# A change to a kernel

A Trainium2 kernel in raw Bass. Each change is traced through the code before it is run; then its result is given, and at the end why.

## The inputs

From the reference program:

~~~python
D_MODEL = 1024
BATCH = 1
SEQ = 1024
DEPTH = 1
GRID_W = 64
CTX_LEN = 256
N_MOD = 6
DIFF_HEADS = 4
DIFF_DH = 64
DIFF_VD = 2 * DIFF_DH
ATTN_WIDTH = DIFF_HEADS * DIFF_VD
HY_WIDTH = D_MODEL - ATTN_WIDTH
HY_ORDER = 2
HY_DIRS = 2
HY_EMB_DIM = 33
HY_BANDS = (HY_EMB_DIM - 1) // 2
HY_FILTER_ORDER = 64
HY_DECAY_TARGET = 1e-2
HY_FAST_DECAY_PCT = 0.3
HY_SLOW_DECAY_PCT = 1.5
Q_COLS = DIFF_HEADS * 2 * DIFF_DH
K_COLS = Q_COLS
V_COLS = ATTN_WIDTH
HY_COLS = (HY_ORDER + 1) * HY_WIDTH
IN_COLS = Q_COLS + K_COLS + V_COLS + HY_COLS
MIX_WIDTH = ATTN_WIDTH + HY_WIDTH
D_FF = 2816
SHORT_CONV = 3
ROPE_BASE = 10000.0
QBLOCK = 128
EPS = 1e-6
F32 = jnp.float32
CHUNK = 64
LEFT_CHUNKS = 8
HEAD_DIM = 64
N_HEADS_A = 8
N_HEADS_B = 8
WIDTH_A = N_HEADS_A * HEAD_DIM
WIDTH_B = N_HEADS_B * HEAD_DIM
MAX_REL = 128
N_REL = 2 * MAX_REL + 1
QUERY_BLOCK = 128
CONV_WIDTH = 3
IN_WIDTH = 3 * WIDTH_A + 3 * WIDTH_B + 2 * D_MODEL
_drawn_inputs = setup_inputs
def setup_inputs(seed=0):
    out = dict(first_inputs(seed))
    for name, value in second_inputs(seed + 1).items():
        if name != "x":
            out[name + "_2"] = value
    return out
def setup_inputs(seed=0):
    import zlib
    import numpy as np
    out = dict(_drawn_inputs(seed))
    spreads = {}
    factors = {'b_mod': 3.11,
     'norm_mix': 8.0,
     'norm_ffn': 8.0,
     'lam_q1': 8.0,
     'lam_k1': 8.0,
     'lam_q2': 5.138,
     'lam_k2': 22.221,
     'subln': 8.0,
     'hy_conv_b': 5.324,
     'hy_freq': 8.0,
     'hy_norm': 8.0,
     'ffn_conv_b': 8.0,
     'norm1_g_2': 5.795,
     'q_norm_g_2': 8.0,
     'k_norm_g_2': 8.0,
     'rel_bias_2': 6.343,
     'norm2_g_2': 3.804,
     'ffn_conv_b_2': 7.855}
    for name, (base, spread) in spreads.items():
        noise = np.random.default_rng([zlib.crc32(name.encode()), seed]).standard_normal(out[name].shape)
        drawn = base * np.exp(spread * noise) if base else spread * noise
        out[name] = __import__('jax').numpy.asarray(drawn.astype(out[name].dtype))
    for name, factor in factors.items():
        out[name] = (out[name] * factor).astype(out[name].dtype)
    return out
~~~

## The kernel

This version passes the check below. Parts that the changes do not touch are left out, as marked.

~~~python
from contextlib import ExitStack
import math
import numpy as np
import concourse.bass as bass
from concourse import mybir
F32 = mybir.dt.float32
F32R = mybir.dt.float32r
ALU = mybir.AluOpType
ACT = mybir.ActivationFunctionType
AX = mybir.AxisListType
DFF = 2816
NF = DFF // 128
# ... lines 13 to 21 left out
_o = 0
for _n, _c in SMALL:
    SOFF[_n] = _o
    _o += _c
NSMALL = _o
# ... lines 27 to 32 stand in the diff
        for i in range(8):
            if o == 0 and i >= 6:
                out.append(("wmod", 2 + i))
            out.append((("fcos", "fsin")[i // 4], i % 4))
# ... lines 37 to 48 stand in the diff
    def units(name, order):
        out.extend((name, i, "unit") for i in order)
    def ffn(up, down):
        units(up, range(N_PRE))
        for i in range(NF):
            out.extend([(up, i, "first"), (up, NF + i, "rest" if i < N_PRE else "full")])
        for _ in range(2):
            units(down, DOWN)
    halves = [*range(8), *range(3, 8)]
    units("wout", halves)
    ffn("up", "down")
    for _ in range(2):
        units("proj2", range(32, 40))
    for a, b in P2:
        out.extend([("proj2", a, "first"), ("proj2", b, "full")])
    units("br", range(8))
    units("wout2", halves)
# ... lines 66 to 70 left out
    def mark(self, *key):
        self.count += self.by
        assert self.final or key not in self.value, key
        assert not self.final or self.value[key] == self.count, key
        self.value[key] = self.count
        return self.sem, self.by
    def at(self, *key):
        assert not self.final or key in self.value, key
        return self.sem, self.value.get(key, self.by)
# ... lines 80 to 84 left out
    def then_inc(self, *a):
        return self
# ... lines 87 to 130 left out
class Pieces:
    def __init__(self, sched):
        self.part, self.index, self.pos, self.held_by, self.last_of = [], {}, [], {}, {}
        pos = 0
        for j, (name, i, kind) in enumerate(sched):
# ... lines 136 to 153 left out
PRODUCTS = {"full": ("m1", "m6", "m5", "m7", "m2", "m3", "m4"), "rest": ("m6", "m5", "m7", "m3", "m4")}
def load_weights(k, e, upto):
    while k.next_load < min(upto + 1, len(k.sched)):
        j = k.next_load
        name, i, kind = k.sched[j]
        if j >= N_RAW:
            b = j - N_RAW
            before = k.sched[b][2]
            if before == "whole":
                e.wait_ge(*k.used.get(b, k.nothing))
            elif before == "unit":
                e.wait_ge(*k.low.at(b, None))
            elif before == "first":
                e.wait_ge(*sums_of(k, b + 1).at(b + 1, "s4"))
                if (b + 1, "m2") in k.pieces.index:
                    e.wait_ge(*k.low.at(b + 1, "m2"))
            else:
                e.wait_ge(*k.low.at(b, "m4"))
        e.dma_start(k.RAW[:, j % N_RAW, :], k.A["w_" + name][i]).then_inc(*k.raw[j % N_RAW].mark(j))
        k.next_load += 1
# ... lines 174 to 178 left out
    before = j - 2 if k.sched[j - 2][2] in PRODUCTS else None
# ... lines 180 to 207 left out
def split_high(k, e, upto, done=None):
    if done is None:
        done = k.pieces.last_of.get(upto - 3, -1)
    last = k.pieces.last_of[min(upto, len(k.sched) - 1)]
    while k.next_high <= last:
        p = k.next_high
        j, x = k.pieces.part[p]
        if x is not None and not freed_by(k, p, done):
            return
        k.next_high += 1
        src, there = part_source(k, j, x)
        e.wait_ge(*there)
        for b in k.pieces.before(p):
            e.wait_ge(*k.used.get(b if b[1] else b[0], k.nothing))
        e.activation(part_slot(k, p)[0], src, ACT.Copy).then_inc(*k.high.mark(j, x))
def split_low(k, e, upto, done=None):
    if done is None:
        done = k.pieces.last_of.get(upto - 2, -1)
    last = k.pieces.last_of[min(upto, len(k.sched) - 1)]
    while k.next_low <= last:
        p = k.next_low
        j, x = k.pieces.part[p]
        if x is not None and not freed_by(k, p, done):
            return
        k.next_low += 1
        hi, lo = part_slot(k, p)
        e.wait_ge(*k.high.at(j, x))
        e.tensor_tensor(lo, part_source(k, j, x)[0], hi.bitcast(F32), ALU.subtract).then_inc(*k.low.mark(j, x))
def split_high_by(k, e, part):
# ... lines 237 to 240 left out
    if n > k.next_high:
        split_high(k, e, k.pieces.part[n - 1][0], p)
def split_low_by(k, e, part):
# ... lines 244 to 247 left out
    if n > k.next_low:
        split_low(k, e, k.pieces.part[n - 1][0], p)
def take(k, e, name, i):
    j = k.next_unit
    assert k.sched[j][0:2] == (name, i), (j, k.sched[j], name, i)
    k.next_unit += 1
    if k.sched[j][2] == "whole":
        e.wait_ge(*k.raw[j % N_RAW].at(j))
        return j, k.RAW[:, j % N_RAW, :], None
    e.wait_ge(*k.low.at(j, None))
    return j, *part_slot(k, k.pieces.index[j, None])
# ... lines 259 to 261 left out
def mm3(e, out, lh, ll, rh, rl, first, last):
    e.matmul(out, lh, rh, start=first, stop=False)
    e.matmul(out, lh, rl, start=False, stop=False)
    return e.matmul(out, ll, rh, start=False, stop=last)
def blk(i, n=128):
    return slice(i * n, (i + 1) * n)
def pairs_start():
# ... lines 269 to 275 left out
    return {key: 2 * (n % 3) for n, key in enumerate(order)}
def table(k, n):
    return k.tables[n] if n < 16 else k.tables[15] + n - 15
def pe_start(k, e):
    s, PS, H = k.start, k.PS, k.H
    P = k.pairs_start
    free = {b: [] for b in range(8)}
    def claim(b):
        for x in free[b]:
            e.wait_ge(*x)
# ... lines 286 to 288 left out
    free[6] = [s.act.at("lam")]
# ... lines 290 to 299 left out
        free[b] = [s.dve.at("arg", i, 0)]
    def w(o, mt):
# ... lines 302 to 304 left out
        claim(b)
        claim(b + 1)
# ... lines 307 to 310 left out
        free[b] = free[b + 1] = [s.dve.at("hw", o, mt)]
    def mod(n):
        j, u, _ = take(k, e, "wmod", n)
        e.wait_ge(*s.dve.at("csl", 1))
        for h in range(2):
            if n % 8 == 0:
                claim(6 + h)
            x = e.matmul(PS[0:2, 6 + h, :], k.csl[:, n % 8, :], u[:, blk(h, 512)], start=n % 8 == 0, stop=n % 8 == 7)
        x.then_inc(*s.pe.mark("mod", n))
        k.used[j] = s.pe.at("mod", n)
    def columns(o):
        e.wait_ge(*s.act.at("mod", o))
# ... lines 323 to 326 left out
        free[6], free[7] = [s.act.at("mod", o)], [s.dve.at("modc", o)]
    def transform(o, i):
        part, ft = i // 4, i % 4
        j, uh, ul = take(k, e, ("fcos", "fsin")[part], ft)
        b = P["k", o, i]
        for par in range(2):
            claim(b + par)
            for q in range(4):
                kk = 4 * par + q
                e.wait_ge(*s.dve.at("lo", o, kk))
                x = mm3(e, PS[:, b + par, :], uh[:, blk(kk)], ul[:, blk(kk)], H[:, 0, kk, blk(part, 512)], H[:, 1, kk, blk(part, 512)], q == 0, q == 3)
        x.then_inc(*s.pe.mark("k", o, i))
        k.used[j] = s.pe.at("k", o, i)
        free[b], free[b + 1] = [s.dve.at("ko", o, i, 1)], [s.act.at("ks", o, i)]
    for mt in range(8):
        w(0, mt)
        mod(mt)
    for i in range(8):
        if i >= 6:
            w(1, i - 6)
            mod(2 + i)
# ... lines 348 to 350 left out
    for mt in range(2, 8):
        w(1, mt)
        mod(8 + mt)
    for i in range(8):
        transform(1, i)
        if i == 0:
            e.wait_ge(*s.pool.at("sumx", 7))
            for h in range(2):
                bx = P["rx",] + h
                claim(bx)
# ... lines 361 to 363 left out
            claim(bx)
# ... lines 365 to 370 left out
def act_start(k, e):
    s, PS, H = k.start, k.PS, k.H
# ... lines 373 to 392 left out
    for o in range(2):
        for mt in range(8):
# ... lines 395 to 410 left out
            if mt in (5, 7):
                split_high(k, e, table(k, 8 * o + (mt - 5) // 2))
# ... lines 413 to 415 left out
        for i in range(8):
            n = 8 * o + i
            if i == 1:
                e.wait_ge(*s.pe.at("mod", 8 * o + 7))
                if o:
                    e.wait_ge(*s.pe.at("columns", 0))
                e.activation(k.zf[0:2, :], k.PS[0:2, 6:8, :].rearrange("p a n -> p (a n)"), ACT.Copy).then_inc(*s.act.mark("mod", o))
            if o or i < 6:
                split_high(k, e, table(k, n + 2))
# ... lines 425 to 446 left out
    split_high(k, e, table(k, 18))
# ... lines 448 to 450 left out
def dve_start(k, e):
    s, PS, H = k.start, k.PS, k.H
# ... lines 453 to 517 left out
    for o in range(2):
        for mt in range(8):
# ... lines 520 to 528 left out
            if mt == 6:
                split_low(k, e, table(k, 8 * o))
        low(o, 7)
        split_low(k, e, table(k, 8 * o + 1))
        for i in range(8):
            n = 8 * o + i
            if o or i < 6:
                split_low(k, e, table(k, n + 2))
# ... lines 537 to 542 left out
            for c, op in enumerate((ALU.add, ALU.subtract)):
# ... lines 544 to 573 left out
def sp_start(k, e):
# ... lines 575 to 589 left out
    load_weights(k, e, 3)
# ... lines 591 to 593 left out
def slots_qkv():
    order = [("v", i) for i in range(4)] + [("vc",)]
    for n in range(8):
        order += [("rope", n, 0), ("rope", n, 1)]
        if n >= 4:
            order.append(("kc", n))
    order += [("hy", n) for n in range(12)]
    return {key: (i % 6, order[i - 6] if i >= 6 else None) for i, key in enumerate(order)}
def pairs_qkv():
    order = []
    for n in range(8):
        order.append(("qk", n))
        if n >= 4:
            order.append(("kc", n))
    order += [("hy", n) for n in range(12)]
    first = 19 + 2 + 8
    return {key: 2 * ((first + n) % 3) for n, key in enumerate(order)}
def ev_free(k, e, key):
    before = k.slots_qkv[key][1]
    if before is None:
        return
    if before[0] == "rope" and before[2] == 1:
# ... lines 616 to 618 left out
def pe_qkv(k, e, free):
    s, PS, H, Hc = k.qkv, k.PS, k.H, k.Hc
    P = k.pairs_qkv
    def claim(b):
        for x in free[b]:
            e.wait_ge(*x)
    state = {"sum": 0}
    def mod_sums():
        gr = state["sum"]
        state["sum"] += 1
        e.wait_ge(*s.dve.at("mod", 8 * gr + 7))
        claim(7)
        a = k.macc[gr % 2]
        for q in range(8):
# ... lines 633 to 643 stand in the diff
            for q in range(2):
                kt = 2 * u_ + q
                e.wait_ge(*s.dve.at("x_lo", kt, i // 4))
                if kt == 0:
# ... lines 648 to 685 stand in the diff
            bc = P["kc", n]
            claim(bc)
            for q in range(8):
                x = mm3(e, PS[:, bc, 0:256], uh[:, blk(q)], ul[:, blk(q)], Hc[:, 0, q, :], Hc[:, 1, q, :], q == 0, q == 7)
# ... lines 690 to 713 stand in the diff
    s, PS, H, Hc = k.qkv, k.PS, k.H, k.Hc
    P = k.pairs_qkv
    after(e, *k.start.every())
    for i in range(8):
        for h in range(2):
            e.wait_ge(*s.dve.at("x", i, h))
            e.activation(H[:, 0, i, blk(h, 512)], k.X[:, i, blk(h, 512)], ACT.Identity, bias=k.modx[:, i:i + 1]).then_inc(*s.act.mark("x_hi", i, h))
    after(e, *k.st_ko)
# ... lines 722 to 761 stand in the diff
    after(e, *k.start.every())
    def x_low(i, h):
        e.wait_ge(*s.act.at("x_hi", i, h))
        e.scalar_tensor_tensor(H[:, 1, i, blk(h, 512)], k.X[:, i, blk(h, 512)], k.modx[:, i:i + 1], H[:, 0, i, blk(h, 512)].bitcast(F32),
                               ALU.add, ALU.subtract).then_inc(*s.dve.mark("x_lo", i, h))
    def c_low(i):
        e.wait_ge(*s.act.at("c_hi", i))
        e.scalar_tensor_tensor(Hc[:, 1, i, :], k.xc[:, i, :], k.modc[:, i:i + 1], Hc[:, 0, i, :].bitcast(F32),
# ... lines 770 to 776 left out
            x_low((n - 1) // 2, (n - 1) % 2)
    e.wait_ge(*k.in_ctx.at(1))
    for i in range(9):
        if i < 8:
            x = k.xc[:, i, :]
# ... lines 782 to 791 stand in the diff
        e.tensor_copy(k.ev[:, sl, 0:512], PS[:, i, :]).then_inc(*s.dve.mark("v", i))
    def mod(n):
        j = k.first_rest[n]
        gr, q = n // 8, n % 8
        a = k.macc[gr % 2]
        u = k.RAW[:, j % N_RAW, :]
        c = k.csl[:, q, 0:1]
        e.wait_ge(*k.raw[j % N_RAW].at(j))
        if q == 0:
            if gr >= 2:
                e.wait_ge(*s.pe.at("mod", gr - 2))
            e.tensor_scalar(a, u, c, None, ALU.mult).then_inc(*s.dve.mark("mod", n))
        else:
# ... lines 805 to 816 stand in the diff
        a, b = k.slots_qkv["rope", n, 0][0], k.slots_qkv["rope", n, 1][0]
        e.wait_ge(*k.in_rope.last())
        e.wait_ge(*s.pool.at("rcos", n))
        for h in range(2):
            sl = blk(h, 512)
            e.wait_ge(*s.pe.at("rope", n, h))
            e.tensor_tensor(k.ev[:, a, sl], PS[:, 6, :], k.rope[:, 1, sl], ALU.mult).then_inc(*s.dve.mark("rsin", n, h))
# ... lines 824 to 831 stand in the diff
            sl = k.slots_qkv["kc", n][0]
# ... lines 833 to 859 stand in the diff
    e.wait_ge(*s.dve.at("modx"))
    e.scalar_tensor_tensor(k.gsc[:, 16:24], k.modx[:, 32:40], 1.0, k.small[:, nf:nf + 8], ALU.add, ALU.mult).then_inc(*s.dve.mark("g_ffn"))
def load_head(k, e, h):
    s = h % 2
# ... lines 864 to 868 left out
def pool_qkv(k, e):
    s = k.qkv
    def store(key, dst, src):
        sl = k.slots_qkv[key][0]
        before = k.slots_qkv[key][1]
        if before and not (before[0] == "rope" and before[2] == 1):
# ... lines 875 to 879 left out
    for i in range(0, 8, 2):
        sl = k.slots_qkv["v", i // 2][0]
        e.wait_ge(*s.dve.at("v", i))
        e.wait_ge(*s.act.at("v", i))
        store(("v", i // 2), k.d_v[2 + i:4 + i].rearrange("t p n -> p t n"), k.ev[:, sl, :].rearrange("p (t n) -> p t n", t=2))
    e.wait_ge(*s.dve.at("vc"))
    e.wait_ge(*s.act.at("vc"))
    store(("vc",), k.d_v[0:2].rearrange("t p n -> p t n"), k.ev[:, k.slots_qkv["vc",][0], :].rearrange("p (t n) -> p t n", t=2))
    def rope(n):
        a, b = k.slots_qkv["rope", n, 0][0], k.slots_qkv["rope", n, 1][0]
        e.wait_ge(*k.in_rope.last())
        e.wait_ge(*s.act.at("rope", n))
        ev_free(k, e, ("rope", n, 1))
        e.tensor_tensor(k.ev[:, b, :], k.ev[:, a, :], k.rope[:, 0, :], ALU.mult).then_inc(*s.pool.mark("rcos", n))
        e.wait_ge(*s.dve.at("radd", n))
        store(("rope", n, 0), k.d_q[n] if n < 4 else k.d_k[n - 4][:, 256:1280], k.ev[:, a, :])
    for n in range(8):
        if n:
            rope(n - 1)
        if n >= 4:
            e.wait_ge(*s.dve.at("kc", n))
            store(("kc", n), k.d_k[n - 4][:, 0:256], k.ev[:, k.slots_qkv["kc", n][0], 0:256])
    rope(7)
    for n in range(4):
        e.wait_ge(*k.st_ev[k.slots_qkv["v", n][0]].at("v", n))
    e.wait_ge(*k.st_ev[k.slots_qkv["vc",][0]].at("vc"))
    for n in range(8):
        e.wait_ge(*k.st_ev[k.slots_qkv["rope", n, 0][0]].at("rope", n, 0))
        if n >= 4:
            e.wait_ge(*k.st_ev[k.slots_qkv["kc", n][0]].at("kc", n))
    load_head(k, e, 0)
    load_head(k, e, 1)
    for n in range(12):
# ... lines 913 to 919 stand in the diff
    e.dma_start(k.perm[:, :], k.A["perm"][:, :]).then_inc(*k.in_rope.mark(1))
CHUNKS = [(0, 512), (512, 1024), (1024, 1280)]
def wide(k, m):
    return k.PS[:, 3 * m:3 * m + 3, :].rearrange("p a n -> p (a n)")[:, 0:1280]
# ... lines 924 to 926 left out
def pe_att1(k, e, free):
    s, PS = k.att1, k.PS
    def claim(b):
        for x in free[b]:
            e.wait_ge(*x)
    def scores(j):
        h, t = j // 8, j % 8
        e.wait_ge(*k.in_head[h % 2].at(h, 2))
        for c, (a, b) in enumerate(CHUNKS):
            for m in range(2):
                claim(3 * m + c)
# ... lines 938 to 942 left out
    def turn(j, c):
        claim(6)
# ... lines 945 to 949 left out
        free[6] = [(s.dve if c else s.act).at("turn", j, c)]
    def values_of(g, kbs):
        if kbs[0] == 0:
            claim(7)
# ... lines 954 to 961 left out
    def norms(g):
        claim(7)
# ... lines 964 to 992 left out
def act_att1(k, e):
    s, PS, H = k.att1, k.PS, k.H
    st, E, O, sq = k.st1, k.E1, k.O1t, k.sq1
    after(e, *k.qkv.every())
    for n in range(6, 12):
        e.wait_ge(*k.st_ev[k.slots_qkv["hy", n][0]].at("hy", n))
# ... lines 999 to 1045 left out
def dve_att1(k, e):
    s, PS = k.att1, k.PS
    st, E, fac = k.st1, k.E1, k.fac1
    after(e, *k.qkv.every())
    for n in range(6, 12):
        e.wait_ge(*k.st_ev[k.slots_qkv["hy", n][0]].at("hy", n))
# ... lines 1052 to 1073 left out
        at = blk(g, 2)
# ... lines 1075 to 1092 left out
    s, fac, O, H = k.att1, k.fac1, k.O1t, k.H
# ... lines 1094 to 1109 left out
def mirror_slot(k, c):
    return k.tp[:, c, :] if c < 2 else k.kt[:, c - 2, :]
def pe_hyena(k, e, free):
    s, PS, H, QR = k.hyena, k.PS, k.H, k.QR
    def claim(b):
        for x in free[b]:
            e.wait_ge(*x)
    for o in range(2):
        for c, banks in [(0, range(6)), (1, range(6)), (2, range(6)), (0, (6, 7)), (1, (6, 7)), (2, (6, 7)), (3, range(8))]:
            e.wait_ge(*s.dve.at("plus", o, c))
            e.wait_ge(*(s.pool.at("minus", 0, c) if o == 0 and c < 3 else s.dve.at("minus", o, c)))
            for b in banks:
                claim(b)
# ... lines 1123 to 1129 left out
        for ft in range(8):
            j, uh, ul = take(k, e, "dfwd", ft)
            b = 2 * (ft % 4)
            for pm in range(2):
                claim(b + pm)
                for q in range(4):
                    e.wait_ge(*s.dve.at("p_lo", o, 4 * pm + q))
                    x = mm3(e, PS[:, b + pm, :], uh[:, blk(4 * pm + q)], ul[:, blk(4 * pm + q)],
                            H[:, 0, 4 + q, blk(pm, 512)], H[:, 1, 4 + q, blk(pm, 512)], q == 0, q == 3)
            x.then_inc(*s.pe.mark("fwd", o, ft))
            k.used[j] = s.pe.at("fwd", o, ft)
            free[b] = free[b + 1] = [s.dve.at("kx", o, ft, 3)]
        whole = 5 + o
        for ft in range(whole):
            j, uh, ul = take(k, e, "dinv", ft)
            e.wait_ge(*s.dve.at("q_lo", o, ft))
            for c in range(4):
                for pm in range(2):
                    if ft == 0:
                        claim(2 * c + pm)
                    x = mm3(e, PS[:, 2 * c + pm, :], QR[:, 0, ft, blk(4 * pm + c)], QR[:, 1, ft, blk(4 * pm + c)],
                            uh[:, blk(pm, 512)], ul[:, blk(pm, 512)], ft == 0, False)
            x.then_inc(*s.pe.mark("inv_used", o, ft))
            k.used[j] = s.pe.at("inv_used", o, ft)
        held = {}
        for c in range(4):
# ... lines 1156 to 1158 left out
            for ft, pm in order:
                if ft not in held:
                    held[ft] = take(k, e, "dinv", ft)
                    k.used[held[ft][0]] = s.pe.at("inv", o, 3)
                    e.wait_ge(*s.dve.at("q_lo", o, ft))
                _, uh, ul = held[ft]
                x = mm3(e, PS[:, 2 * c + pm, :], QR[:, 0, ft, blk(4 * pm + c)], QR[:, 1, ft, blk(4 * pm + c)],
                        uh[:, blk(pm, 512)], ul[:, blk(pm, 512)], False, ft == 7)
# ... lines 1167 to 1171 left out
def act_hyena(k, e):
    s, PS, H, QR = k.hyena, k.PS, k.H, k.QR
    after(e, *k.att1.every())
    unit = k.unit_hyena
    for o in range(2):
# ... lines 1177 to 1182 left out
        for ft in range(8):
            split_high(k, e, unit + 3)
# ... lines 1185 to 1188 left out
        for ft in range(8):
            if ft < 5 + o:
                split_high(k, e, unit + 3)
# ... lines 1192 to 1206 left out
        else:
            split_high(k, e, unit + 2)
    split_high(k, e, unit + 2)
# ... lines 1210 to 1215 left out
def dve_hyena(k, e):
    s, PS, H, QR = k.hyena, k.PS, k.H, k.QR
    z, tp, kt = k.z, k.tp, k.kt
    after(e, *k.att1.every())
    unit = k.unit_hyena
# ... lines 1221 to 1228 left out
    for o in range(2):
# ... lines 1230 to 1237 left out
        for ft in range(8):
            split_low(k, e, unit + 2)
# ... lines 1240 to 1242 left out
            kr, ki = kt[:, q, 0:512], kt[:, q, 512:1024]
# ... lines 1244 to 1257 left out
        for ft in range(8):
            if ft < 6 + o:
                split_low(k, e, unit + 2)
# ... lines 1261 to 1278 left out
        split_low(k, e, unit)
# ... lines 1280 to 1282 left out
    split_low(k, e, unit + 2)
# ... lines 1284 to 1297 left out
def pool_hyena(k, e):
    s = k.hyena
    z, tp, kt, H = k.z, k.tp, k.kt, k.H
    after(e, *k.att1.every())
    def load_k(o, ft):
        q = ft % 2
        e.wait_ge(*(s.pool.at("q", o, ft - 2, 1) if ft >= 2 else s.pe.at("turn", o, 2) if ft == 0 else s.pe.at("turn", o, 3, 7)))
        e.dma_start(kt[:, q, :], k.d_K[8 * o + ft]).then_inc(*k.in_kt[q].mark("k", o, ft))
# ... lines 1306 to 1308 left out
    for o in range(2):
        load_k(o, 0)
        for ft in range(8):
# ... lines 1312 to 1314 left out
            kr, ki = kt[:, q, 0:512], kt[:, q, 512:1024]
# ... lines 1316 to 1329 left out
def sp_hyena(k, e):
    load_weights(k, e, k.unit_hyena + 3)
    for n in range(4):
        e.wait_ge(*k.st_ev[k.slots_qkv["hy", n][0]].at("hy", n))
# ... lines 1334 to 1337 left out
class Half:
    def __init__(self, s, units, x_src, gate, tok, begun, first, gcol, shcol):
        self.s, self.units, self.x_src, self.gate = s, units, x_src, gate
# ... lines 1341 to 1343 left out
        self.unit = [n for n, _ in both] + list(range(3, 13))
    def starts(self, t):
        return self.unit[t] not in self.unit[:t]
    def ends(self, t):
        return self.unit[t] not in self.unit[t + 1:]
def res(k, i, h):
    return k.HTf[:, 2 - h, i // 4, i % 4, :]
def pe_halves(k, e, O, free):
    s, PS, H = O.s, k.PS, k.H
    def claim(b):
        for x in free[b]:
            e.wait_ge(*x)
    def part(t, u, k0, k1):
        h = O.seq[t][1]
        for q in range(k0, k1):
            for w in O.tok(q, h):
                e.wait_ge(*w)
            if q == 0:
                claim(t % 6)
            x = mm3(e, PS[:, t % 6, :], u[0][:, blk(q)], u[1][:, blk(q)], H[:, 0, q, blk(h, 512)], H[:, 1, q, blk(h, 512)], q == 0, q == 7)
        return x
    held = {}
    for n in range(O.begun):
        j, *u = take(k, e, O.units, n)
        held[n] = j, u
        for h in range(2):
            part(O.seq.index((n, h)), u, 0, 4)
        if n == 0:
            claim(6)
# ... lines 1373 to 1378 left out
        elif n == 1:
            e.wait_ge(*k.hyena.dve.at("norm_inv"))
            for h in range(2):
                claim(6 + h)
# ... lines 1383 to 1386 left out
    for t, (n, h) in enumerate(O.seq):
        if O.starts(t) and n not in held or t >= 6:
            j, *u = take(k, e, O.units, n)
            held[n] = j, u
        j, u = held[n]
# ... lines 1392 to 1396 left out
        if O.ends(t):
            k.used[j] = s.pe.at("out", t)
# ... lines 1399 to 1418 left out
def act_halves(k, e, O):
    s, H = O.s, k.H
    for t, (n, h) in enumerate(O.seq):
        if O.starts(t):
            split_high(k, e, O.first + O.unit[t] + 3)
# ... lines 1424 to 1452 left out
def dve_halves(k, e, O):
    s, PS, H = O.s, k.PS, k.H
# ... lines 1455 to 1459 left out
    for t, (n, h) in enumerate(O.seq):
        if O.starts(t):
            split_low(k, e, O.first + O.unit[t] + 2)
# ... lines 1463 to 1483 left out
    split_low(k, e, O.first + 15)
    low(7)
def pool_halves(k, e, O):
    s = O.s
    for t, (n, h) in enumerate(O.seq):
# ... lines 1489 to 1564 left out
DOWN = [NF - 4, NF - 3, NF - 2, NF - 1] + list(range(NF - KEEP))
class Up:
# ... lines 1567 to 1572 left out
    def last_before(self, i, x):
        order = PRODUCTS["rest" if i < N_PRE else "full"]
# ... lines 1575 to 1582 left out
def pe_up(k, e, F, free):
    s, PS, O = F.s, k.PS, F.O
    def product(x, i, w):
# ... lines 1586 to 1588 left out
        free[b] = [up_left(F, x, i)]
        for q in range(4):
            e.wait_ge(*block_ready(O, f, q))
            hi, lo = block(k, f, q)
            y = mm3(e, PS[:, b, :], w[0][:, blk(q)], w[1][:, blk(q)], hi, lo, q == 0, q == 3)
        y.then_inc(*s.pe.mark(x, i))
    held = {}
    def pre1(i):
        j, uh, ul = take(k, e, F.up, i)
        held[i] = j, uh, ul
        product("m1", i, (uh[:, 0:512], ul[:, 0:512]))
    def pre2(i):
        j, uh, ul = held[i]
        product("m2", i, (uh[:, 512:1024], ul[:, 512:1024]))
        k.used[j] = s.pe.at("m2", i)
    pre1(0)
    free = half_sum(k, e, O, free, 1)
    pre1(1)
    free = half_spread(k, e, O, free, 1)
# ... lines 1608 to 1611 left out
    for i in range(NF):
        j = F.pair[i]
        assert k.sched[j][0:2] == (F.up, NF + i) and k.next_unit == j - 1
        k.next_unit += 2
        for x in PRODUCTS[k.sched[j][2]]:
            product(x, i, take_part(k, e, j, x))
            k.used[j, x] = s.pe.at(x, i)
# ... lines 1619 to 1621 left out
def act_up(k, e, F):
    s, PS, O = F.s, k.PS, F.O
# ... lines 1624 to 1679 left out
    split_high(k, e, F.pair[0], k.pieces.index[pre[5]])
# ... lines 1681 to 1702 left out
    s, PS, O = F.s, k.PS, F.O
# ... lines 1704 to 1849 left out
def pe_down(k, e, F, free):
    s, PS = F.s, k.PS
    held = []
    for n in range(2 * NF):
        hf, first, last = n // NF, n % NF == 0, n % NF == NF - 1
        j, uh, ul = take(k, e, F.down, DOWN[n % NF])
# ... lines 1856 to 1870 left out
        k.used[j] = s.pe.at("hs", n)
    for d, dt in enumerate(ORDER):
        for m, (j, uh, ul, hs) in enumerate(held):
            x = mm3(e, PS[:, dt, :], uh[:, blk(dt)], ul[:, blk(dt)], hs[:, 0, :], hs[:, 1, :], False, m == 1)
        x.then_inc(*s.pe.mark("down", 1, d))
        free[dt] = [s.dve.at("x", 1, d)]
        if d == 1 and not F.second:
            free = mid_sum(k, e, F, free, 0)
    for j, _, _, _ in held:
        k.used[j] = s.pe.at("down", 1, 7)
# ... lines 1881 to 1892 left out
    s, PS, dt = F.s, k.PS, ORDER[d]
# ... lines 1894 to 1974 left out
        free[b] = [s.dve.at("fac", h, 2 if w else 1)]
# ... lines 1976 to 1981 left out
    s, PS, r, r1 = k.mid, k.PS, k.RR[:, 0, :], mid_r1(k, h)
# ... lines 1983 to 2044 left out
def pe_values(k, e, F, h, free):
    s, PS, H = k.proj2, k.PS, k.H
    for vs in range(2):
        for u_ in range(4):
            j, uh, ul = take(k, e, "proj2", 32 + 4 * vs + u_)
            for i in range(4 * h, 4 * h + 4):
                b = v_bank(h, vs, i)
                for q in range(2):
                    kt = 2 * u_ + q
                    e.wait_ge(*k.mid.dve.at("lo", kt, h))
# ... lines 2055 to 2058 left out
            x.then_inc(*s.pe.mark("v", h, vs, u_))
# ... lines 2060 to 2119 left out
def dve_mid(k, e, F):
# ... lines 2121 to 2135 left out
    for u in range(8):
        split_low(k, e, k.unit_proj2 + u + 2)
# ... lines 2138 to 2161 left out
    for u in range(8):
        if u < 7:
            split_low(k, e, k.unit_proj2 + 8 + u + 2)
        else:
            split_low(k, e, k.unit_proj2 + 17, k.pieces.last_of[k.unit_proj2 + 14])
# ... lines 2167 to 2184 left out
def slots_proj2():
    order = [("v", vs, i) for h in range(2) for vs in range(2) for i in (2 * h, 2 * h + 1)]
    order += [("n", n) for pair in P2 for n in pair]
    return {key: (i % 6, order[i - 6] if i >= 6 else None) for i, key in enumerate(order)}
def ev2_free(k, e, key):
    before = k.slots_proj2[key][1]
# ... lines 2191 to 2193 left out
    sl, before = k.slots_proj2[key]
# ... lines 2195 to 2209 left out
def pe_proj2(k, e, F, free):
    s, PS = k.proj2, k.PS
    def claim(b):
        for x in free[b]:
            e.wait_ge(*x)
    def square_sums(i):
        e.wait_ge(*s.dve.at("sel", 2))
        claim(2)
        for a, n in enumerate(P2[i]):
# ... lines 2219 to 2223 left out
        free[2] = [s.dve.at("m", i)]
    free = pe_values(k, e, F, 0, free)
    free = pe_values(k, e, F, 1, free)
    for i, (n0, n1) in enumerate(P2):
        j = p2_unit(k, i)
        assert k.sched[j][0:2] == ("proj2", n1) and k.next_unit == j - 1
        k.next_unit += 2
        for x in PRODUCTS["full"]:
            w, f, b = take_part(k, e, j, x), FACTOR[x], p2_bank(x, i)
            claim(b)
            for q in range(4):
                e.wait_ge(*mid_block_ready(k, f, q))
                hi, lo = block(k, f, q)
                y = mm3(e, PS[:, b, :], w[0][:, blk(q)], w[1][:, blk(q)], hi, lo, q == 0, q == 3)
            y.then_inc(*s.pe.mark(x, i))
            k.used[j, x] = s.pe.at(x, i)
# ... lines 2240 to 2243 left out
def act_proj2(k, e):
# ... lines 2245 to 2247 left out
    def finish(i):
        for a, n in enumerate(P2[i]):
# ... lines 2250 to 2283 left out
def dve_proj2(k, e):
    s, PS = k.proj2, k.PS
# ... lines 2286 to 2297 left out
    for i, (n0, n1) in enumerate(P2):
# ... lines 2299 to 2352 left out
    at = k.in_pair[s]
    e.dma_start(k.k2[:, s, :], k.d_qk2[8 * br + 4 + p]).then_inc(*at.mark(n, 0))
    e.dma_start(k.v2[:, s], k.d_v2[br][:, :, blk(p)].rearrange("t p n -> p t n")).then_inc(*at.mark(n, 1))
def pool_proj2(k, e):
    s = k.proj2
    def store(i):
        for a, n in enumerate(P2[i]):
# ... lines 2360 to 2428 left out
def sp_proj2(k, e):
    load_weights(k, e, k.unit_proj2 + 15)
# ... lines 2431 to 2433 left out
    load_weights(k, e, k.unit_branch + 2)
# ... lines 2435 to 2452 left out
        m, unit = span(br, t)[1] // 128, []
# ... lines 2454 to 2477 left out
def pe_att2(k, e, free):
    s, PS = k.att2, k.PS
    def claim(b):
        for x in free[b]:
            e.wait_ge(*x)
    def scores(u):
        br, p, t = UNITS[u]
        lo, n = span(br, t)
        pn, g, at = 4 * br + p, u // 2, score_at(u)
        e.wait_ge(*k.in_pair[pn % 2].at(pn, 1))
        e.wait_ge(*k.in_q[g % 2].at(g))
        for a in range(0, n, 512):
            w = min(512, n - a)
            for hh in range(2):
                b, r = 2 * hh + (at + a) // 512, slice(64 * hh, 64 * hh + 64)
                claim(b)
                x = e.matmul(PS[:, b, 0:w], k.q2[r, g % 2, blk(t % 2)], k.k2[r, pn % 2, lo * 128 + a:lo * 128 + a + w],
                             start=True, stop=br == 0 or a + w < n)
                free[b] = [s.dve.at("biased", u, hh) if br == 0 else s.act.at("take", u, hh)]
# ... lines 2497 to 2503 left out
    def turn(u, xs):
        br, p, t = UNITS[u]
        for x in xs:
# ... lines 2507 to 2509 left out
            claim(b)
            for i, hh in enumerate(heads):
# ... lines 2512 to 2517 left out
    def values_of(g, half):
# ... lines 2519 to 2522 left out
        if half == 0:
# ... lines 2524 to 2526 left out
            claim(b)
        for i, (kb, cols) in list(enumerate(sums))[m * half:m + m * half]:
# ... lines 2529 to 2534 left out
        free[b] = [s.dve.at("o", g) if br == 0 else s.dve.at("o_lo", g)]
# ... lines 2536 to 2555 left out
def act_att2(k, e):
    s, PS, H = k.att2, k.PS, k.H
    st, E, Sc = k.st2, k.E2, k.Sc
    def exponents(u, hh):
        br, p, t = UNITS[u]
        n, sl = span(br, t)[1], slot(u, hh)
        if br == 0:
            ev = E[:, sl, 0:n]
# ... lines 2564 to 2566 left out
            e.activation(ev, ev, ACT.Exp, bias=st[:, sl, 0:1], accum_out=st[:, sl, 1:2]).then_inc(*s.act.mark("exp", u, hh))
# ... lines 2568 to 2573 left out
        e.activation(Sc[:, sl, 0:n], z, ACT.Sigmoid).then_inc(*s.act.mark("take", u, hh))
# ... lines 2575 to 2621 left out
def dve_att2(k, e):
    s, PS, H = k.att2, k.PS, k.H
    st, E, B = k.st2, k.E2, k.B
    e.wait_ge(*k.proj2.pe.at("m4", NP2 - 1))
    def biased(u, hh):
# ... lines 2627 to 2629 left out
        n, sl = span(br, t)[1], slot(u, hh)
        ev = E[:, sl, 0:n]
# ... lines 2632 to 2634 left out
        e.tensor_tensor(ev, scores_of(k, u, hh), B[:, 2 * p + hh, 640 - n:640], ALU.add).then_inc(*s.dve.mark("biased", u, hh))
        e.wait_ge(*s.dve.at("biased", u, hh))
        e.tensor_reduce(st[:, sl, 0:1], ev, AX.X, ALU.max, negate=True).then_inc(*s.dve.mark("max", u, hh))
# ... lines 2638 to 2648 left out
        n, sl = span(1, UNITS[u][2])[1], slot(u, hh)
# ... lines 2650 to 2665 left out
        at = blk(t // 2, 256)
# ... lines 2667 to 2698 left out
def pool_att2(k, e):
    s, E, Sc = k.att2, k.E2, k.Sc
    for u in range(NU + 2):
# ... lines 2702 to 2709 left out
        if u + 1 < NU and UNITS[u + 1][0] == 1:
            n = span(1, UNITS[u + 1][2])[1]
            for hh in range(2):
# ... lines 2713 to 2715 left out
                e.wait_ge(*s.act.at("take", u + 1, hh))
# ... lines 2717 to 2719 left out
def pe_branch(k, e, free):
    s, PS, H = k.branch, k.PS, k.H
    def claim(b):
        for x in free[b]:
            e.wait_ge(*x)
    for n in range(8):
        j, uh, ul = take(k, e, "br", n)
        for br in range(2):
            b = 2 * ((2 * n + br) % 4)
            for h in range(2):
                claim(b + h)
                for q in range(4):
                    e.wait_ge(*att2_ready(k, br, q, h))
                    w = blk(4 * br + q)
                    x = mm3(e, PS[:, b + h, :], uh[:, w], ul[:, w], H[:, 0, 4 * br + q, blk(h, 512)], H[:, 1, 4 * br + q, blk(h, 512)], q == 0, q == 3)
            x.then_inc(*s.pe.mark("br", n, br))
            free[b] = free[b + 1] = [s.dve.at("gated", n, br)]
        k.used[j] = s.pe.at("br", n, 1)
    return free
def act_branch(k, e):
    s, H = k.branch, k.H
    after(e, *k.att2.every())
    for n in range(8):
        split_high(k, e, k.unit_branch + n + 3)
# ... lines 2744 to 2747 left out
def dve_branch(k, e):
    s, H = k.branch, k.H
# ... lines 2750 to 2754 left out
    for n in range(8):
        split_low(k, e, k.unit_branch + n + 2)
        sl = 2 * (n % 2)
# ... lines 2758 to 2766 left out
    s, H = k.branch, k.H
# ... lines 2768 to 2784 left out
def pe_program(k, e):
    free = pe_start(k, e)
    free = pe_qkv(k, e, free)
    free = pe_att1(k, e, free)
    free = pe_hyena(k, e, free)
    free = pe_halves(k, e, k.O1, free)
    free = pe_up(k, e, k.F1, free)
    free = pe_down(k, e, k.F1, free)
    free = pe_proj2(k, e, k.F1, free)
    free = pe_att2(k, e, free)
    free = pe_branch(k, e, free)
    free = pe_halves(k, e, k.O2, free)
    free = pe_up(k, e, k.F2, free)
    pe_down(k, e, k.F2, free)
    assert k.next_unit == len(k.sched)
# ... lines 2800 to 2849 left out
def sp_program(k, e):
# ... lines 2851 to 2854 left out
    load_weights(k, e, len(k.sched))
def build(nc, A, OUT):
    with ExitStack() as ctx:
# ... lines 2858 to 2898 left out
        k.H = keep("H", [128, 2, 8, 1024], F32R)
# ... lines 2900 to 2905 left out
        rest = base - (base - place[0]) // 512 * 512
        def stage(at, *tensors):
            out = []
            for name, shape, dt in tensors:
                out.append(nc.alloc_sbuf_tensor_at(name, shape, dt, offset=rest + at))
                at += -(-4 * math.prod(shape[1:]) // 32) * 32
            assert rest + at <= nc.sbuf_usable_end, (name, rest + at)
# ... lines 2913 to 2922 left out
        k.q1, k.k1, k.v1, k.Hc, k.rope, k.perm = stage(
            37888, ("q1", [128, 2, 1024], F32), ("k1", [128, 2, 1280], F32), ("v1", [128, 2, 10, 128], F32),
            ("Hc", [128, 2, 8, 256], F32R), ("rope", [128, 2, 1024], F32), ("perm", [128, 128], F32))
        k.xc = k.k1[:, :, :].rearrange("p a n -> p (a n)")[:, 0:2048].rearrange("p (k n) -> p k n", k=8)
        k.ev, k.macc = k.X[:, 0:6], [k.X[:, 6], k.X[:, 7]]
# ... lines 2928 to 2932 left out
        k.z, k.kt, k.rh = stage(74752, ("z", [128, 4, 1024], F32), ("kt", [128, 2, 1024], F32), ("rh", [4, 256], F32))
# ... lines 2934 to 2951 left out
        k.PS = ctx.enter_context(nc.psum_tensor("PS", [128, 8, 512], F32))
# ... lines 2953 to 2962 left out
        k.d_res, k.d_hid = scr("scr_res", [8, 128, 1024]), scr("scr_hid", [NF - KEEP, 128, 1024])
        k.d_qk2, k.d_v2, k.d_g = scr("scr_qk2", [16, 128, 1024]), scr("scr_v2", [2, 8, 128, 512]), scr("scr_g", [16, 128, 1024])
        k.d_rq = scr("scr_rq", [4, 32, 128])
        k.sched = schedule()
# ... lines 2967 to 2972 stand in the diff
        k.slots_proj2, k.turns_att2 = slots_proj2(), turns_att2()
        def at_qkv(q, h):
            if q < 4:
                return [k.att1.pool.at("o_lo", 4 * q + 2 * h + 1)]
# ... lines 2977 to 2985 left out
        def programs(pe, act, dve, pool, sp):
            k.next_load = k.next_high = k.next_low = k.next_unit = 0
            k.used = {}
# ... lines 2989 to 2997 left out
def constants():
# ... lines 2999 to 3009 left out
    rope = np.zeros((128, 2, 1024), f32)
    perm = np.zeros((128, 128), f32)
    for p in range(128):
# ... lines 3013 to 3016 left out
        rope[p, 0] = np.cos(ang)
        sgn = -1.0 if d % 32 < 16 else 1.0
        rope[p, 1] = sgn * np.sin(ang)
        partner = p + 16 if d % 32 < 16 else p - 16
        perm[partner, p] = 1
    K["rope"], K["perm"] = rope, perm
# ... lines 3023 to 3062 left out
def layout(x):
# ... lines 3064 to 3075 left out
    def units(Wm):
# ... lines 3077 to 3087 left out
    out["w_wqkv"] = np.concatenate([units(wi[:, 0:1024]), vunits(wi[:, 1024:1536])])
    out["w_whyp"] = units(wi[:, 1536:3072])
    out["w_wout"] = units(g["w_out"][0])
    out["w_up"] = units(g["ffn_w_up"][0])
    out["w_down"] = g["ffn_w_down"][0].reshape(NF, 128, 1024)
    w2 = g["w_in_2"][0]
    out["w_proj2"] = np.concatenate([units(w2[:, 0:1024]), units(w2[:, 1536:2560]), units(w2[:, 3072:5120]),
                                     vunits(w2[:, 1024:1536]), vunits(w2[:, 2560:3072])])
    wa, wb = g["w_branch_a_2"][0], g["w_branch_b_2"][0]
    out["w_br"] = np.ascontiguousarray(np.concatenate([units(wa), units(wb)], 2))
    out["w_wout2"] = units(g["w_out_2"][0])
    out["w_up2"] = units(g["w_ffn_up_2"][0])
# ... lines 3100 to 3121 left out
~~~

## The check

Each version is built for the chip and then run in the instruction-level simulator with its race detector on. The run must end, and the outputs must be finite and agree with the reference within bounds. A version can fail by a data race, a semaphore race, a deadlock, NaN or inf, wrong values, a read of memory that it has not written, or a refusal by the build. The simulator fills memory that was never written with NaN and refuses most reads of bytes that still belong to an earlier tile.

## Change 1, to the kernel above

~~~diff
--- before.py
+++ after.py
@@ -27,6 +27,8 @@
 WHOLE = ("wmod", "wmodr")
 N_RAW = 4
 N_HL = 3
+def mods_at(n):
+    return 3 if n < 4 else 2 if n < 10 else 0
 def schedule():
     out = [("wmod", j) for j in range(8)]
     for o in range(2):
@@ -37,12 +39,11 @@
         if o == 0:
             out += [("wmod", j) for j in range(10, 16)]
     rest = [("wmodr", j) for j in range(32)]
-    out += [("wqkv", i) for i in range(8, 12)]
-    for i in [*range(8, 12), *range(8)]:
+    out += [("wqkv", i) for i in [*range(8, 12), 8]]
+    for i in range(8):
         out += [("wqkv", i), rest.pop(0)]
     for i in range(12):
-        out += [("whyp", i), rest.pop(0)]
-    out += rest
+        out += [("whyp", i)] + [rest.pop(0) for _ in range(mods_at(i))]
     for _ in range(2):
         out += [("dfwd", i) for i in range(8)] + [("dinv", i) for i in range(8)]
     out = [(name, i, "whole" if name in WHOLE else "unit") for name, i in out]
@@ -633,11 +634,8 @@
             c = 2 * (16 + 8 * gr + q)
             x = e.matmul(PS[:, 7, c:c + 1], a[:, blk(q)], k.ones[:, 0:1], start=True, stop=True)
         x.then_inc(*s.pe.mark("mod", gr))
-    def one_mod(n):
-        k.next_unit += 1
-        if n % 8 == 4 and n > 8:
-            mod_sums()
     free[6], free[7] = [k.start.act.at("mod", 1)], [k.start.dve.at("modc", 1)]
+    held = {}
     for u_ in range(4):
         j, uh, ul = take(k, e, "wqkv", 8 + u_)
         for i in range(8):
@@ -648,38 +646,45 @@
                     claim(i)
                 x = mm3(e, PS[:, i, :], H[:, 0, kt, blk(i)], H[:, 1, kt, blk(i)], uh[:, blk(q, 512)], ul[:, blk(q, 512)], kt == 0, kt == 7)
         x.then_inc(*s.pe.mark("v", u_))
-        k.used[j] = s.pe.at("v", u_)
+        k.used[j] = s.pe.at("v", 0) if u_ == 0 else s.pe.at("vc", u_ - 1)
+        held[u_] = uh, ul
     for i in range(0, 8, 2):
         free[i], free[i + 1] = [s.dve.at("v", i)], [s.act.at("v", i)]
-    for u_ in range(4):
-        j, uh, ul = take(k, e, "wqkv", 8 + u_)
+    for n, u_ in enumerate((1, 2, 3, 0)):
+        if u_ == 0:
+            j, *held[0] = take(k, e, "wqkv", 8)
+            k.used[j] = s.pe.at("vc", 3)
+        uh, ul = held[u_]
         for i in range(2):
+            if n == 0:
+                claim(i)
             for q in range(2):
                 kt = 2 * u_ + q
                 e.wait_ge(*s.dve.at("c_lo", kt))
-                if kt == 0:
-                    claim(i)
-                x = mm3(e, PS[:, i, :], Hc[:, 0, kt, blk(i)], Hc[:, 1, kt, blk(i)], uh[:, blk(q, 512)], ul[:, blk(q, 512)], kt == 0, kt == 7)
-        x.then_inc(*s.pe.mark("vc", u_))
-        k.used[j] = s.pe.at("vc", u_)
-        one_mod(u_)
+                x = mm3(e, PS[:, i, :], Hc[:, 0, kt, blk(i)], Hc[:, 1, kt, blk(i)], uh[:, blk(q, 512)], ul[:, blk(q, 512)], n == q == 0, n == 3 and q == 1)
+        x.then_inc(*s.pe.mark("vc", n))
     free[0], free[1] = [s.dve.at("vc")], [s.act.at("vc")]
-    def rope(n):
+    def rope(n, h):
         sl = k.slots_qkv["rope", n, 0][0]
         e.wait_ge(*k.in_rope.last())
         e.wait_ge(*s.act.at("rope", n))
-        for h in range(2):
-            claim(6)
-            e.matmul(PS[:, 6, :], k.perm[:, :], k.ev[:, sl, blk(h, 512)], start=True, stop=True).then_inc(*s.pe.mark("rope", n, h))
-            free[6] = [s.dve.at("rsin", n, h)]
+        claim(6)
+        e.matmul(PS[:, 6, :], k.perm[:, :], k.ev[:, sl, blk(h, 512)], start=True, stop=True).then_inc(*s.pe.mark("rope", n, h))
+        free[6] = [s.dve.at("rsin", n, h)]
+    def projected(b, h, uh, ul):
+        claim(b + h)
+        for q in range(8):
+            x = mm3(e, PS[:, b + h, :], uh[:, blk(q)], ul[:, blk(q)], H[:, 0, q, blk(h, 512)], H[:, 1, q, blk(h, 512)], q == 0, q == 7)
+        return x
     for n in range(8):
         j, uh, ul = take(k, e, "wqkv", n)
         b = P["qk", n]
         for h in range(2):
-            claim(b + h)
-            for q in range(8):
-                x = mm3(e, PS[:, b + h, :], uh[:, blk(q)], ul[:, blk(q)], H[:, 0, q, blk(h, 512)], H[:, 1, q, blk(h, 512)], q == 0, q == 7)
-        x.then_inc(*s.pe.mark("qk", n))
+            x = projected(b, h, uh, ul)
+            if h:
+                x.then_inc(*s.pe.mark("qk", n))
+            if n:
+                rope(n - 1, h)
         free[b] = free[b + 1] = [s.act.at("rope", n)]
         k.used[j] = s.pe.at("qk", n)
         if n >= 4:
@@ -690,24 +695,21 @@
             x.then_inc(*s.pe.mark("kc", n))
             free[bc] = free[bc + 1] = [s.dve.at("kc", n)]
             k.used[j] = s.pe.at("kc", n)
-        if n:
-            rope(n - 1)
-        one_mod(4 + n)
-    rope(7)
+        k.next_unit += 1
     for n in range(12):
         j, uh, ul = take(k, e, "whyp", n)
         b = P["hy", n]
         for h in range(2):
-            claim(b + h)
-            for q in range(8):
-                x = mm3(e, PS[:, b + h, :], uh[:, blk(q)], ul[:, blk(q)], H[:, 0, q, blk(h, 512)], H[:, 1, q, blk(h, 512)], q == 0, q == 7)
-        x.then_inc(*s.pe.mark("hy", n))
+            x = projected(b, h, uh, ul)
+            if h:
+                x.then_inc(*s.pe.mark("hy", n))
+            if n == 0:
+                rope(7, h)
         free[b] = free[b + 1] = [s.dve.at("hy", n, 1)]
         k.used[j] = s.pe.at("hy", n)
-        one_mod(12 + n)
-    for n in range(24, 32):
-        one_mod(n)
-    mod_sums()
+        k.next_unit += mods_at(n)
+        if n in (0, 3, 6, 10):
+            mod_sums()
     free[7] = [s.dve.at("modx")]
     return free
 def act_qkv(k, e):
@@ -722,40 +724,30 @@
     for i in range(8):
         e.wait_ge(*s.dve.at("c", i))
         e.activation(Hc[:, 0, i, :], k.xc[:, i, :], ACT.Identity, bias=k.modc[:, i:i + 1]).then_inc(*s.act.mark("c_hi", i))
-    unit = 32
-    for u_ in range(4):
-        split_high(k, e, unit + 3)
-        unit += 1
+    units = k.qkv_units
+    split_high(k, e, units[3])
     e.wait_ge(*s.dve.at("c_lo", 7))
     e.wait_ge(*s.pe.at("v", 3))
     for i in range(0, 8, 2):
         sl = k.slots_qkv["v", i // 2][0]
         e.activation(k.ev[:, sl, 512:1024], PS[:, i + 1, :], ACT.Copy).then_inc(*s.act.mark("v", i))
-    for u_ in range(4):
-        split_high(k, e, unit + 4)
-        unit += 2
+    split_high(k, e, units[6])
     e.wait_ge(*s.pe.at("vc", 3))
     e.activation(k.ev[:, k.slots_qkv["vc",][0], 512:1024], PS[:, 1, :], ACT.Copy).then_inc(*s.act.mark("vc"))
     for n in range(8):
-        split_high(k, e, unit + 3)
-        unit += 1
+        split_high(k, e, units[min(7 + n, 13)])
         sl = k.slots_qkv["rope", n, 0][0]
         ev_free(k, e, ("rope", n, 0))
         e.wait_ge(*s.pe.at("qk", n))
         e.activation(k.ev[:, sl, :], k.two(P["qk", n]), ACT.Copy, scale=0.125 if n < 4 else 1.0).then_inc(*s.act.mark("rope", n))
-        split_high(k, e, unit + 3)
-        unit += 1
     cb, cw = SOFF["hy_conv_b"], SOFF["hy_conv_w"]
     for n in range(12):
-        split_high(k, e, unit + 3)
-        unit += 1
+        split_high(k, e, units[14 + n])
         ev_free(k, e, ("hy", n))
         e.wait_ge(*s.pe.at("hy", n))
         o = k.ev[:, k.slots_qkv["hy", n][0], :]
         e.activation(o, k.two(P["hy", n]), ACT.Identity, bias=k.small[:, cb + n:cb + n + 1], scale=k.small[:, cw + 12 + n:cw + 13 + n]).then_inc(*s.act.mark("hy", n))
-        split_high(k, e, unit + 3)
-        unit += 1
-    split_high(k, e, unit + 8 + 2)
+    split_high(k, e, units[27])
 def dve_qkv(k, e):
     s, PS, H, Hc = k.qkv, k.PS, k.H, k.Hc
     P = k.pairs_qkv
@@ -782,10 +774,8 @@
             e.scalar_tensor_tensor(x, x, k.gsc[:, 8 + i:9 + i], k.Rc[:, :], ALU.mult, ALU.mult).then_inc(*s.dve.mark("c", i))
         if i:
             c_low(i - 1)
-    unit = 32
-    for u_ in range(4):
-        split_low(k, e, unit + 2)
-        unit += 1
+    units = k.qkv_units
+    split_low(k, e, units[3])
     e.wait_ge(*s.pe.at("v", 3))
     for i in range(0, 8, 2):
         sl = k.slots_qkv["v", i // 2][0]
@@ -805,12 +795,7 @@
             e.wait_ge(*s.dve.at("mod", n - 1))
             e.scalar_tensor_tensor(a, u, c, a, ALU.mult, ALU.add).then_inc(*s.dve.mark("mod", n))
         k.used[j] = s.dve.at("mod", n)
-    for u_ in range(4):
-        split_low(k, e, unit + 2)
-        unit += 1
-        mod(u_)
-        split_low(k, e, unit + 2)
-        unit += 1
+    split_low(k, e, units[6])
     e.wait_ge(*s.pe.at("vc", 3))
     e.tensor_copy(k.ev[:, k.slots_qkv["vc",][0], 0:512], PS[:, 0, :]).then_inc(*s.dve.mark("vc"))
     def rope(n):
@@ -824,8 +809,8 @@
         e.wait_ge(*s.dve.at("rsin", n, 1))
         e.tensor_tensor(k.ev[:, a, :], k.ev[:, a, :], k.ev[:, b, :], ALU.add).then_inc(*s.dve.mark("radd", n))
     for n in range(8):
-        split_low(k, e, unit + 2)
-        unit += 1
+        split_low(k, e, units[min(7 + n, 13)])
+        mod(n)
         if n:
             rope(n - 1)
         if n >= 4:
@@ -833,27 +818,21 @@
             ev_free(k, e, ("kc", n))
             e.wait_ge(*s.pe.at("kc", n))
             e.tensor_copy(k.ev[:, sl, 0:256], PS[:, P["kc", n], 0:256]).then_inc(*s.dve.mark("kc", n))
-        mod(4 + n)
-        split_low(k, e, unit + 2)
-        unit += 1
-    rope(7)
     cw = SOFF["hy_conv_w"]
+    mods = iter(range(8, 32))
     for n in range(12):
-        split_low(k, e, unit + 2)
-        unit += 1
+        split_low(k, e, units[14 + n])
+        if n == 0:
+            rope(7)
+        for _ in range(mods_at(n)):
+            mod(next(mods))
         o, p = k.ev[:, k.slots_qkv["hy", n][0], :], k.two(P["hy", n])
         w0, w2 = k.small[:, cw + n:cw + n + 1], k.small[:, cw + 24 + n:cw + 25 + n]
         e.wait_ge(*s.act.at("hy", n))
         e.scalar_tensor_tensor(o[:, 1:1024], p[:, 0:1023], w0, o[:, 1:1024], ALU.mult, ALU.add).then_inc(*s.dve.mark("hy", n, 0))
         e.wait_ge(*s.dve.at("hy", n, 0))
         e.scalar_tensor_tensor(o[:, 0:1023], p[:, 1:1024], w2, o[:, 0:1023], ALU.mult, ALU.add).then_inc(*s.dve.mark("hy", n, 1))
-        mod(12 + n)
-        split_low(k, e, unit + 2)
-        unit += 1
-    for n in range(24, 32):
-        mod(n)
-        unit += 1
-    split_low(k, e, unit + 1)
+    split_low(k, e, units[26])
     b0, nf = SOFF["b_mod"], SOFF["norm_ffn"]
     e.wait_ge(*s.pe.at("mod", 3))
     e.tensor_tensor(k.modx[:, 16:48], k.mv[:, 0, 16:48], k.small[:, b0 + 16:b0 + 48], ALU.add).then_inc(*s.dve.mark("modx"))
@@ -913,7 +892,7 @@
         e.wait_ge(*s.dve.at("hy", n, 1))
         store(("hy", n), k.d_hy[n], k.ev[:, k.slots_qkv["hy", n][0], :])
 def sp_qkv(k, e):
-    load_weights(k, e, 37)
+    load_weights(k, e, k.qkv_units[5])
     after(e, *k.start.every(), *k.st_ko)
     e.dma_start(k.xc, k.A["ctxT"].rearrange("k p n -> p k n")).then_inc(*k.in_ctx.mark(1))
     e.dma_start(k.rope[:, :, :], k.A["rope"][:, :, :]).then_inc(*k.in_rope.mark(0))
@@ -2967,6 +2946,7 @@
         k.pieces = Pieces(k.sched)
         names = [name for name, _, _ in k.sched]
         k.tables = [j for j, name in enumerate(names) if name in ("fcos", "fsin")]
+        k.qkv_units = [j for j, name in enumerate(names) if name in ("wqkv", "whyp", "dfwd")][:28]
         k.first_rest = [j for j, name in enumerate(names) if name == "wmodr"]
         k.unit_hyena, k.unit_proj2, k.unit_branch = names.index("dfwd"), names.index("proj2"), names.index("br")
         k.pairs_start, k.pairs_qkv, k.slots_qkv = pairs_start(), pairs_qkv(), slots_qkv()
~~~

### Trace

1. Hunks in order.
 - `mods_at(n)`: new count of modulation units per `whyp` unit (3, 2 or 0).
 - `schedule`: `wqkv` 8-11 come once, then 8 again; eight (`wqkv`, `wmodr`) pairs; then each `whyp` with 3/2/0 `wmodr`.
 - `pe_qkv`: `one_mod` goes; `k.used` for v units 33-35 moves to `vc` marks; `vc` runs u_ = 1, 2, 3 from held slots, then 0 from its second copy, banks 0 and 1; `rope(n, h)` is split by half, bank 6; `mod_sums` (bank 7) runs after `whyp` 0, 3, 6, 10.
 - `act_qkv`, `dve_qkv`: splits go by `k.qkv_units`; DVE `mod` calls are regrouped; `rope(7)` moves into the `whyp` loop.
 - `sp_qkv`: load limit `k.qkv_units[5]`.
 - build: `k.qkv_units`.

2. Schedule positions. Start holds 8 + (8 + 2 + 6) + 8 = 32 units, matching the old `unit = 32`. New: v units at 32-35, second 8 at 36, `wqkv` 0-7 at 37, 39, ..., 51 with `wmodr` 0-7 at 38, ..., 52. `whyp` 0-11 sit at 53, 57, 61, 65, 69, 72, 75, 78, 81, 84, 87, 88; `dfwd` 0 at 89. Modulations: 8 + 4*3 + 6*2 = 32, all of `rest`. So `qkv_units` = 32..36, 37..51 by 2, those twelve, 89, 90, 91: 5 + 8 + 12 + 3 = 28. PE's `next_unit` goes 32→36 over v, 37 after `vc`, +2 per pair to 53, then 1 + `mods_at(n)` up to 89, so the assertion in `take` holds.

3. Do the held slots survive? `N_HL = 3`; the body of `Pieces` is left out, so a three-slot rotation is taken from the name and from `before(p)`. Unit 35 then replaces 32, and `split_high` waits `used[32]` = `v 0`. 36 replaces 33, waiting `vc 0`, which is the trip n = 0 with u_ = 1. 37 replaces 34 (`vc 1`, u_ = 2); 39 replaces 35 (`vc 2`, u_ = 3); 41 replaces 36 (`vc 3`). Each used mark is the last reader of that slot. `split_low` writes the low half after `high`, so it inherits the same wait.

4. Can `vc` deadlock? PE n = 0 claims banks 0 and 1, waiting on DVE `v 0` and ACT `v 0`; both engines reach these after `v 3` and the split of 35 (which needs only `v 0`). PE runs `vc 0..2` without unit 36. ACT's `split_high(units[6])` does 36 (after `vc 0`), 37, 39, and only then waits `vc 3`. DVE does the same lows, then waits `vc 3`. PE's n = 3 needs only low 36. The raw loads: 36 after low 32, 37 after low 33, 38 after low 34, 39 after low 35. None looks ahead; the limit of 37 in `sp_qkv` is the same number as before. The cycle does not exist.

5. Accumulation in `vc`. `n == q == 0` is true only for the first matmul per bank; stop at n = 3, q = 1. kt runs 2..7, 0, 1, each once. `mm3` starts only its first matmul, so `first_mm` is issued once per bank. The Trainium skill's PSUM page says that it clears the bits of its whole bank; i = 0 and i = 1 are in different banks. `j, *held[0] = take(...)` stores the two operands. Correct sums.

6. Projection loop, raw loads against `mod`. DVE trip n splits 41 + 2n, then `mod(n)`. n = 0: raw 40 waits low 36, 41 waits low 37; `mod(0)` reads raw 38. n = 1: raw 42 waits `used[38]` = `mod 0`, already issued; 43 waits low 39. n = 5: 51 needs 50 after `mod 4`. n = 6: unit 53, with 52 after `mod 5`; n = 7 splits nothing new. SP in order never needs a `mod` later than the split that awaits the load.

7. Is the split `rope` safe? PE trip n: half 0, `rope(n-1, 0)`, half 1 marking `qk n`, `rope(n-1, 1)`. The first waits ACT `rope n-1`, produced after `qk n-1`. The second claims bank 6, waiting `rsin(n-1, 0)`. DVE reaches that in trip n after its split of `units[7+n]`, which ACT makes after `used` of `wqkv` n-1 (`qk n-1` or `kc n-1`), both earlier on PE. `mod(n)` is fed as in step 6. `radd` overwrites slot a only after `rsin(n, 1)`, which follows both PE reads.
 The last, `rope(7)`: PE inside `whyp` 0; DVE at n = 0 after splitting 57, whose raw loads need `mod 6`, `mod 7` and low 53. All precede it. Pool's `rope(7)` produces `rcos 7` independently and waits `radd 7`. `hy` 3 reuses the slot of `rope 7, 0` (index 28 - 6 = 22) and waits its store, made possible by DVE n = 0.

8. `whyp` loop by hand. n = 0: mods 8, 9, 10 (raw 54-56; 54 waits `mod 6`, 56 `mod 7`). n = 1: unit 61 needs 58-60 after mods 8-10, then mods 11-13. n = 2: mods 14-16. `mod 16` writes `macc[0]` and waits PE `mod 0`, issued after `whyp` 0 and requiring only `mod 7`. n = 4: unit 72 has b = 68, `mod 19`, done at n = 3. n = 6: `mod 24` waits PE `mod 1`, after `whyp` 3, requiring `mod 15` of n = 2. n = 9: mods 30, 31. PE sums after `whyp` 6 need `mod 23` (DVE n = 5); after `whyp` 10 need `mod 31` (n = 9). n = 11: unit 89 after `mod 30`; 90 after `mod 31`; 91 after low 87. No cycle is found.

9. Slots here: the split of `units[14+n]` replaces `units[11+n]`, i.e. `whyp` n-2, while ACT has already waited `hy n-1`. PE's next unit is already split. Bank pairs rotate by three and wait `hy` n-3's DVE mark.

10. Could early `mod(0)` spoil `macc` = `X[:, 6]`? It follows DVE's wait on `vc 3`; `v 3` already required every `x_lo`, hence every `x_hi` read of `X`. Within a group each `mod` waits for the previous one. Bank 7 receives only PE writes in this stage, to distinct columns; `modx` reads after PE `mod 3`.

11. Stage exit. Final splits reach 91 (ACT) and 90 (DVE), which are `dfwd` 2 and 1, as before. Four hi/lo units became one second copy, three fewer, so a three-slot rotation keeps its phase. RAW indices are modulo 4 and read by `j` everywhere printed.

12. Weighing: no fault met. The riskiest new access is the overwrite of held unit 33's slot by 36, closed by `k.used[j] = ... s.pe.at("vc", u_ - 1)` with the order `(1, 2, 3, 0)`. The tightest waits, `mod 16` and `mod 24`, are met by earlier PE sums. The remaining doubt is in unprinted lines such as `Pieces`. The version is expected to pass.

Verdict before the run: it passes the check (chance of passing: 90 in 100).

### Result

The version passed the check. It also gave the right result on a Trainium2 chip.

## Why change 1 passed

A near version deadlocked:

~~~text
DeadlockException: Deadlock detected!
simulate(): machine quiescent with 42 timeline(s) still parked — deadlock:
  core 0 I-1464: parked on SemWait { wait: SyncWait { sync_type: semaphore, id: 106, ant_name: Some("qkv_dve_out"), wait_mode: sem_ge_imm, wait_value: Some(83), wait_reg: None }, receive_overhead_ns: 29 }
  core 0 I-1480: parked on De
~~~

From that version to this one:

~~~diff
--- before.py
+++ after.py
@@ -736,5 +736,5 @@
     e.activation(k.ev[:, k.slots_qkv["vc",][0], 512:1024], PS[:, 1, :], ACT.Copy).then_inc(*s.act.mark("vc"))
     for n in range(8):
-        split_high(k, e, units[7 + n])
+        split_high(k, e, units[min(7 + n, 13)])
         sl = k.slots_qkv["rope", n, 0][0]
         ev_free(k, e, ("rope", n, 0))
@@ -743,5 +743,5 @@
     cb, cw = SOFF["hy_conv_b"], SOFF["hy_conv_w"]
     for n in range(12):
-        split_high(k, e, units[15 + n])
+        split_high(k, e, units[14 + n])
         ev_free(k, e, ("hy", n))
         e.wait_ge(*s.pe.at("hy", n))
@@ -810,5 +810,5 @@
         e.tensor_tensor(k.ev[:, a, :], k.ev[:, a, :], k.ev[:, b, :], ALU.add).then_inc(*s.dve.mark("radd", n))
     for n in range(8):
-        split_low(k, e, units[7 + n])
+        split_low(k, e, units[min(7 + n, 13)])
         mod(n)
         if n:
@@ -822,5 +822,5 @@
     mods = iter(range(8, 32))
     for n in range(12):
-        split_low(k, e, units[15 + n])
+        split_low(k, e, units[14 + n])
         if n == 0:
             rope(7)
~~~

The version holds because no DVE split waits for a weight whose load needs a modulation that DVE issues later.

The easiest place to break is trip n = 7 of the projection loop. There `split_low(k, e, units[min(7 + n, 13)])` asks for `units[13]`, unit 53, already split at n = 6, and `mod(n)` runs. The `whyp` loop then asks for `units[14 + n]`: unit 57 at n = 0, after `mod(7)`, and unit 61 at n = 1, after mods 8 to 10.

The near version called `split_low(k, e, units[7 + n])`, so n = 7 asked for unit 57 before `mod(7)`. With `N_RAW = 4`, unit 56 reuses the buffer of unit 52, `wmodr` 7, and `load_weights` waits `k.used.get(b, k.nothing)`, the mark of `mod(7)`. Unit 57 is loaded after 56 in the same loop. DVE waits for the high half of 57, ACT for raw 57, the load of 56 for `mod(7)`, which sits behind DVE's wait. The message shows a wait for `qkv_dve_out` at 83; the full count and engine are not printed. `units[15 + n]` had the same cycle on DVE: unit 61 before mods 8 to 10.

The deciding rule comes from the code: loads go in schedule order, and a whole unit's buffer waits for its use.

The trace in hindsight. The forecast was right. Step 6 decided it, with "n = 7 splits nothing new", which is exactly where the near version stuck; step 8 closes the second place, since unit 61 needs 58-60 after mods 8-10, issued at n = 0. Step 10 is false in one clause, without harm: bank 7 does not get writes only to distinct columns in this stage, since the `v` matmuls for i = 7 fill the whole bank first; `claim(7)` in `mod_sums` waits for ACT's `v 6` copy of it before the sums overwrite it. Step 12 ranked the overwrite of unit 33's slot as the riskiest access; the near run shows the DVE split order was a real risk too. Step 3 rested on the left-out body of `Pieces`; the correct result on the chip agrees with the slot reuse it assumed.

To carry over. When weight splits and buffer-releasing uses are regrouped on one engine, check for each split which earlier loads in the queue it needs, and that every use freeing their buffers is issued before that split.
